# A change to a kernel

A Trainium2 kernel in raw Bass. Each change is traced through the code before it is run; then its result is given, and at the end why.

## The inputs

From the reference program:

~~~python
D_MODEL = 2048
BATCH = 1
SEQ = 512
DEPTH = 2
DEC_BATCH = 8
DEC_SEQ = 16
PAST_LEN = 128
CHUNK = 64
N_A_LAYERS = DEPTH // 2
N_B_LAYERS = DEPTH - N_A_LAYERS
MIX_WIDTH = (3 * D_MODEL) // 4
MEM_WIDTH = D_MODEL // 4
MEM_HEADS = 4
MEM_HEAD_DIM = MEM_WIDTH // MEM_HEADS
N_MEM = 256
SSM_GROUP = 16
SSM_GROUPS = MIX_WIDTH // SSM_GROUP
SSM_STATE = 64
SB_HEAD_DIM = 128
SB_HEADS = MIX_WIDTH // SB_HEAD_DIM
SB_BLOCK = 128
IN_WIDTH = 2 * MIX_WIDTH + 2 * MEM_WIDTH
OUT_WIDTH = MIX_WIDTH + MEM_WIDTH
EPS = 1e-6
DT_MIN = 1e-3
DT_MAX = 1e-1
kernel_name = 'yoco_s5_stickbreaking_stream_step'
~~~

The reference program's inputs, by name, type and shape:

~~~text
x_prompt: float32 [1, 512, 2048]
x_sample: float32 [8, 16, 2048]
cache_k: float32 [8, 128, 12, 128]
cache_v: float32 [8, 128, 12, 128]
cache_mem_k: float32 [2, 8, 256, 4, 128]
cache_mem_v: float32 [2, 8, 256, 4, 128]
state_ssm: float32 [1, 8, 96, 64, 2]
mem_prompt: float32 [1, 256, 2048]
w_in_a: float32 [1, 2048, 4096]
w_out_a: float32 [1, 2048, 2048]
g_pre_a: float32 [1, 2048]
g_post_a: float32 [1, 2048]
ssm_lam_re: float32 [1, 96, 64]
ssm_lam_im: float32 [1, 96, 64]
ssm_log_dt: float32 [1, 96]
ssm_b_re: float32 [1, 96, 64, 16]
ssm_b_im: float32 [1, 96, 64, 16]
ssm_c_re: float32 [1, 96, 16, 64]
ssm_c_im: float32 [1, 96, 16, 64]
ssm_d: float32 [1, 96, 16]
w_glu: float32 [1, 1536, 1536]
b_glu: float32 [1, 1536]
g_kv: float32 [2048]
w_kv: float32 [2048, 3072]
w_in_b: float32 [1, 2048, 4096]
w_out_b: float32 [1, 2048, 2048]
g_pre_b: float32 [1, 2048]
g_post_b: float32 [1, 2048]
w_mem_k: float32 [2, 2048, 512]
w_mem_v: float32 [2, 2048, 512]
~~~

## The kernel

This version passes the check below. Parts that the changes do not touch are left out, as marked.

~~~python
from contextlib import ExitStack
import math
import concourse.bass as bass
from concourse import mybir
F32 = mybir.dt.float32
F32R = mybir.dt.float32r
I32 = mybir.dt.int32
ALU = mybir.AluOpType
ACT = mybir.ActivationFunctionType
AX = mybir.AxisListType
ds = bass.ds
P = 128
D = 2048
KT = D // P
SEQ, NB, DSEQ = 512, 8, 16
NT = SEQ // P + 1
TOK = NT * P
HALF = TOK // 2
MIX, MEMW = 1536, 512
MIXB = MIX // P
NBLK = (2 * MIX + 2 * MEMW) // P
MH, NM = 4, 256
# ... lines 23 to 31 left out
BATCHES = PAIRS // JB
CW = 256
RW = 512
# ... lines 35 to 40 stand in the diff
PARAMS_AT = (4, 6, 8, 10, 12)
SINES, POWERS = 13, (15, 17)
WL_AT = 208 * 1024 - 64
class Order:
    def __init__(self, eng, sem):
        self.eng, self.sem, self.n, self.start = eng, sem, 0, None
# ... lines 47 to 50 left out
    def count(self):
        return self.n if self.start is None else self.start[1] * self.start[2] + self.n
    def wait(self):
        self.eng.wait_ge(self.sem, self.count())
# ... lines 55 to 61 left out
def build(nc, io, out, scr):
    with ExitStack() as ctx:
        def sb(name, shape, dt=F32):
            return ctx.enter_context(nc.sbuf_tensor(name, shape, dt))
        def sem(name):
            return ctx.enter_context(nc.semaphore(name))
        ctx.enter_context(nc.allow_non_contiguous_dma(reason="small tables and states"))
        XH, XL = sb("XH", [P, KT, TOK], F32R), sb("XL", [P, KT, TOK], F32R)
        WH = sb("WH", [P, RING, 1024], F32R)
        WL = nc.alloc_sbuf_tensor_at("WL", [P, RING, 1024], F32R, offset=WL_AT)
        RAW = nc.alloc_sbuf_tensor_at("RAW", [P, RING, 1024], F32, offset=WL_AT)
        EST = sb("EST", [P, 2, TOK])
        ident, tri, ones = sb("ident", [P, P]), sb("tri", [P, P]), sb("ones", [P, P])
        vec = sb("vec", [P, 64])
        ss, rstd, nhalf = sb("ss", [P, 32]), sb("rstd", [P, 32]), sb("nhalf", [P, NT])
        marks = sb("marks", [1, 40])
        FN = 22688
        FA = sb("FA", [P, FN])
        PS = ctx.enter_context(nc.psum_tensor("PS", [P, 8, 512], F32))
        def place(shapes, at=0):
            views = []
            for shape in shapes:
                n = int(math.prod(shape))
                v = FA[:, at:at + n]
                names = "abcde"[:len(shape)]
                if len(shape) > 1:
                    v = v.rearrange("p (" + " ".join(names) + ") -> p " + " ".join(names),
                                    **{names[k]: shape[k] for k in range(len(shape))})
                views.append(v)
                at += n
            assert at <= FN, at
            return views
# ... lines 94 to 97 left out
        phases = {}
        at = 0
        for name, w, kts, cw, gcol, chunks, upc in (
                ("mem", None, 2, RW, None, 4, 8),
                ("in_a", io["w_in_a"][0], 4, CW, 0, 16, 4),
                ("glu", io["w_glu"][0], 3, CW, None, 6, 4),
                ("out_a", io["w_out_a"][0], 2, RW, None, 4, 8),
                ("kv", io["w_kv"], 2, RW, 16, 6, 8),
# ... lines 106 to 112 left out
        for ph in phases.values():
            TABLE += [(ph, k) for c in range(ph.chunks) for k in range(ph.upc)]
        def wview(t, slot, ph):
            return t[:, slot, 0:ph.kts * ph.cw].rearrange("p (k c) -> p k c", k=ph.kts)
        s_ld = [sem(f"weights_loaded{k}") for k in range(RING)]
        s_wh, s_wl, s_wu = sem("weights_high"), sem("weights_low"), sem("weights_used")
        def load_unit(eng, ph, U, k, src):
            slot = k % RING
            if not (isinstance(U, int) and U < RING):
                eng.wait_ge(s_wu, U - RING + 1)
            eng.dma_start(wview(RAW, slot, ph), src).then_inc(s_ld[slot], 16)
        def split_high(eng, ph, U, k):
            slot = k % RING
            eng.wait_ge(s_ld[slot], (U - slot) * (16 // RING) + 16)
            if ph.gcol is None:
                n = ph.kts * ph.cw
                eng.activation(WH[:, slot, 0:n], RAW[:, slot, 0:n], ACT.Copy).then_inc(s_wh, 1)
            else:
                for kt in range(ph.kts):
                    g = ph.gcol + (k % ph.upc) * ph.kts + kt
                    ins = eng.activation(wview(WH, slot, ph)[:, kt, :], wview(RAW, slot, ph)[:, kt, :], ACT.Copy,
                                         scale=vec[:, g:g + 1])
                ins.then_inc(s_wh, 1)
        def split_low(eng, ph, U, k):
            slot = k % RING
            eng.wait_ge(s_wh, U + 1)
            n = ph.kts * ph.cw
            if ph.gcol is None:
                eng.tensor_tensor(WL[:, slot, 0:n], RAW[:, slot, 0:n], WH[:, slot, 0:n].bitcast(F32),
                                  ALU.subtract).then_inc(s_wl, 1)
            else:
                for kt in range(ph.kts):
                    g = ph.gcol + (k % ph.upc) * ph.kts + kt
                    ins = eng.scalar_tensor_tensor(
                        out=wview(WL, slot, ph)[:, kt, :], in0=wview(RAW, slot, ph)[:, kt, :],
                        scalar=vec[:, g:g + 1], in1=wview(WH, slot, ph)[:, kt, :].bitcast(F32),
                        op0=ALU.mult, op1=ALU.subtract)
                ins.then_inc(s_wl, 1)
        def ahead(split, eng, ph, U, k):
            if isinstance(U, int):
                if U + LEAD < UNITS:
                    nph, nk = TABLE[U + LEAD]
                    split(eng, nph, U + LEAD, nk)
            else:
                split(eng, ph, U + LEAD, (k + LEAD) % ph.upc)
        def three(pe, acc, wh, wl, xh, xl, first, last):
            pe.matmul(acc, wh, xh, start=first, stop=False)
            pe.matmul(acc, wh, xl, start=False, stop=False)
            return pe.matmul(acc, wl, xh, start=False, stop=last)
        s_memset = sem("constants_set")
        s_vecd, s_vect, s_vec = sem("vector_rows_loaded"), sem("vector_rows_turned"), sem("vectors_ready")
# ... lines 164 to 173 stand in the diff
        s_par, s_parT, s_parE = sem("params_loaded"), sem("params_turned"), sem("params_copied")
# ... lines 175 to 185 stand in the diff
             (JB * (STEPS + 1) * GH,), (2, JB, STEPS + 1, GH), (2, JB, 2, GH), (G,), (6, 2, JB), (2 * JB,)])
        def x_rows(t):
            if t < NT - 1:
                return io["x_prompt"][0, P * t:P * t + P, :]
            return io["x_sample"].rearrange("b i d -> (b i) d")
# ... lines 191 to 217 left out
        def ssm_params2(dve, mine, part):
# ... lines 219 to 250 left out
            else:
# ... lines 252 to 257 left out
                dve.tensor_scalar(rc, ra, -1.0, math.pi / 2, ALU.mult, ALU.add).then_inc(s_trig, 1)
# ... lines 259 to 285 left out
        def complex_product(eng, mine, dst, a, b, t, ready=None):
            tt = eng.tensor_tensor
            mine(tt(dst[0], a[0], b[0], ALU.mult))
            mine(tt(t, a[1], b[1], ALU.mult))
            mine.wait()
            mine(tt(dst[0], dst[0], t, ALU.subtract))
            mine.wait()
            mine(tt(dst[1], a[0], b[1], ALU.mult))
            mine(tt(t, a[1], b[0], ALU.mult))
            mine.wait()
            if ready is not None:
                tt(dst[1], dst[1], t, ALU.add).then_inc(ready, 1)
                return
            mine(tt(dst[1], dst[1], t, ALU.add))
            mine.wait()
        def ssm_params_pool(pool, mine):
            pool.wait_ge(s_pw, 1)
            def both(a, b):
                return PW[:, a:b, 0, :], PW[:, a:b, 1, :]
# ... lines 305 to 307 left out
            complex_product(pool, mine, both(2, 3), both(1, 2), both(1, 2), t[:, 0:1, :])
            complex_product(pool, mine, both(3, 5), both(1, 3), repeated(both(2, 3), 2), t[:, 0:2, :])
            complex_product(pool, mine, both(5, 9), both(1, 5), repeated(both(4, 5), 4), t[:, 0:4, :])
            q = tuple(CPT(k).unsqueeze(1).broadcast_to([P, 8, PAIRS]) for k in (16, 17))
            back = tuple(PW[:, 7::-1, k, :] for k in range(2))
            complex_product(pool, mine, both(9, 17), back, q, t)
            mine(pool.tensor_copy(PW[:, 17, :, :], PW[:, 8, :, :]))
            mine.wait()
            for k in range(17, 22):
                complex_product(pool, mine, both(k + 1, k + 2), both(k, k + 1), both(k, k + 1), t[:, 0:1, :])
        def ssm_pool(pool, mine, i):
            pool.wait_ge(s_cT, i + 1)
            pool.wait_ge(s_memset, 1)
            for q in range(2):
                for j, name in enumerate(("ssm_c_re", "ssm_c_im")):
                    src = io[name][0].rearrange("(x j q) h p -> x q j h p", q=2, j=JB)[ds(i, 1), q].rearrange("o j h p -> (o j) h p")
                    pool.dma_start(CR[:, j, q * ST:q * ST + ST], src).then_inc(s_crd, 16)
            src = io["state_ssm"][0].rearrange("b (x j q) p r -> x b j (q p r)", q=2, j=JB)[ds(i, 1)].rearrange("o b j f -> (o b) j f")
            pool.dma_start(SR[0:64, :], src).then_inc(s_crd, 16)
            for j, name in enumerate(("ssm_b_re", "ssm_b_im")):
                src = io[name][0].rearrange("(x j q) p h -> x (q p) j h", q=2, j=JB)[ds(i, 1)].rearrange("o m j h -> (o m) j h")
                pool.dma_start(BR[:, j, :, :], src).then_inc(s_brd, 16)
            mine(pool.tensor_copy(PB[:], PW[:, :, :, ds(i * JB, JB)]))
            mine.wait()
            pool.wait_ge(s_brd, i * 32 + 32)
            pool.wait_ge(s_wvT, i + 1)
            pool.wait_ge(s_bb, i + 1)
# ... lines 335 to 338 left out
            complex_product(pool, mine, (BV[:, 0], BV[:, 1]), b, qa, t, s_bv)
# ... lines 340 to 356 left out
        def ssm_pe(pe, ph, i):
# ... lines 358 to 375 left out
            def products_v(part):
# ... lines 377 to 381 left out
                for j in range(4):
                    jj = 4 * part + j
                    for r in range(2):
                        c = r * 2 * NC
                        ins = pe.matmul(PS[:, 4 + j, c:c + 2 * NC], WV[:, (r * JB + jj) * P:(r * JB + jj + 1) * P],
                                        U[:, 2 * jj:2 * jj + 2, :].rearrange("p q c -> p (q c)"), start=(r == 0), stop=True,
                                        skip_group_check=True)
# ... lines 389 to 494 left out
        def ssm_dve(dve, mine, i):
            tt = dve.tensor_tensor
            def level(lv):
# ... lines 498 to 508 left out
                mine(tt(t[2], t[2], t[3], ALU.add))
                mine.wait()
                for k in range(2):
                    new = W[:, k, :, s:PC]
                    mine(tt(new, new, t[2 * k], ALU.add))
                mine.wait()
            def tables():
                mine(dve.tensor_copy(KA[:], PW[:, 17:23, :, ds(i * JB, JB)]))
                mine(dve.tensor_copy(DTS[:], DT[:, ds(i * 2 * JB, 2 * JB)]))
                mine.wait()
            def first():
                dve.wait_ge(s_Ve, i * 2 + 2)
                level(0)
# ... lines 522 to 565 left out
            def late():
                for x, n in ((0, 6), (1, 6), (2, 4)):
                    dve.wait_ge(s_y, i * 3 + 4 + x)
                    o = YS[:, 6 * x:6 * x + n, :]
                    tt(o, o, PS[:, 4 + x, 0:n * NC].rearrange("p (g c) -> p g c", c=NC), ALU.add).then_inc(s_ye, 1)
# ... lines 571 to 585 left out
        ROWS = [("K", 0, 0), ("V", -1, 1)] + [("K", b, (b + 1) % 3) for b in range(1, NB + 1)] + \
# ... lines 587 to 594 left out
        def layer_wait(eng, l, name, count):
            eng.wait_ge(mm[name], l * PER_LAYER[name] + count)
        SRC = ("in_a", "in_b")
        DST = ("out_a", "out_b")
# ... lines 599 to 607 left out
        def mem_pe(pe, l, place_):
            for kind, t in [(k, t) for q, k, t in MEM_STEPS if q == place_]:
                if kind in "KP":
# ... lines 611 to 615 left out
                    if kind == "K":
                        layer_wait(pe, l, f"rows{SLOT['K', t]}", 16 * NTH["K", t])
                        src = MROWS[:, SLOT["K", t]]
                        tiles = [[src[:, mt, h * P:h * P + P] for h in range(MH)] for mt in range(2)]
                    else:
                        layer_wait(pe, l, "probs", t + 1)
                        tiles = [[MPR[:, h, mt * P:mt * P + P] for h in range(MH)] for mt in range(2)]
# ... lines 623 to 637 left out
                elif kind == "s":
# ... lines 639 to 641 left out
                    for mt in range(2):
                        for h in range(MH):
                            ins = pe.matmul(stream_cols(PS[:, 4 + mt, h * P:h * P + P], t), KTM(t + 1)[:, h, mt * P:mt * P + P],
                                            stream_cols(MQ[:, h, SEQ:TOK], t), start=(t == 0 and h == 0), stop=True,
                                            skip_group_check=True)
# ... lines 647 to 773 left out
        def mem_pool(pool, l, then):
            for n, (kind, b, slot) in enumerate(ROWS):
                if n == 1:
                    pool.dma_start(QRAW if l == 0 else MQ[:], scr[SRC[l]][2 * MIXB:2 * MIXB + MH].rearrange("k p n -> p k n")).then_inc(mm["q_loaded"], 16)
                    pool.dma_start(MS[:], scr[SRC[l]][2 * MIXB + MH:NBLK].rearrange("k p n -> p k n")).then_inc(mm["g_loaded"], 16)
                if n == 4:
                    then()
                last = [y for y in ROWS[:n] if y[2] == slot][-1:]
                if slot >= 3:
                    last = [("s", NB - 1, 0)]
# ... lines 784 to 794 left out
                pool.dma_start(MROWS[:, slot], src.rearrange("(t p) h d -> p t (h d)", p=P)).then_inc(mm[f"rows{slot}"], 16)
# ... lines 796 to 801 left out
        F_Y, F_A, F_B = 0, MIXB, MIXB + KT
        ORDER_A = list(range(MIXB, KT)) + list(range(MIXB))
        GATE_BLOCKS = [0, 1, 8, 9, 10, 11]
        ORDER_B = [0, 1, 2, 3, 4, 5, 8, 9, 10, 11, 6, 7, 12, 13, 14, 15]
        def branch(k):
            return AM[:, k, :] if k < MIXB else MQ[:, k - MIXB, :]
        def fill_views(first, k):
            xh, xl, e = XH[:, k, :], XL[:, k, :], branch(k)
            if first == F_A and k < MIXB:
                xh, xl, e = natural(xh), natural(xl), by_step(e)
            return xh, xl, e
        def fill_high(act, first, k):
            xh, xl, e = fill_views(first, k)
            act.activation(xh, e, ACT.Copy).then_inc(s_fh, 1)
        def fill_low(dve, first, n, k):
            xh, xl, e = fill_views(first, k)
            dve.wait_ge(s_fh, first + n + 1)
            dve.tensor_tensor(xl, e, xh.bitcast(F32), ALU.subtract).then_inc(s_fl, 1)
        s_osq = [sem(f"out_squared{l}") for l in range(2)]
        s_osum, s_x1, s_x1st = sem("out_summed"), sem("residual_ready"), sem("x1_stored")
# ... lines 822 to 881 left out
        def loop_wait(pool, s, count):
            count = pool.snap(pool.to_reg(count))
            pool.wait_ge(s_memset, 1)
            pool.wait_ge(s, count)
        def sb_pool(pool, mine, i):
            for r in range(2):
# ... lines 888 to 899 left out
                for src, ready, done in ((SP_, s_sp, s_spm), (WT, s_w, s_wm)):
                    loop_wait(pool, ready, h * 3 + 3)
# ... lines 902 to 905 left out
                    loop_wait(pool, mine.sem, mine.count())
# ... lines 907 to 909 left out
        def sb_act(act, i, r):
            h = i * 2 + r
            def turn():
# ... lines 913 to 915 left out
                act.dma_start(QR[:], scr["in_b"][ds(h, 1)].rearrange("o p n -> (o p) n")).then_inc(s_q, 16)
# ... lines 917 to 935 left out
            def output():
# ... lines 937 to 942 left out
                act.dma_start(scr["out_b"][ds(h, 1)].rearrange("o p n -> (o p) n"), OS[:]).then_inc(s_ost, 16)
            return turn, softplus, exponential, output
        s_ab = sem("magnitudes")
        def sb_dve(dve, mine, i, r):
            h = i * 2 + r
            def softplus():
                dve.wait_ge(s_t, h + 1)
                for x in range(3):
                    dve.scalar_tensor_tensor(out=SP_[:, x, :], in0=PS[:, 4 + x, :], scalar=0.0, in1=TP[:, x, :],
                                             op0=ALU.max, op1=ALU.add).then_inc(s_sp, 1)
# ... lines 953 to 957 left out
                dve.tensor_tensor(SUM0[:, P:], SP_[:, 1, P:3 * P], SUM1[:], ALU.add).then_inc(s_sum, 1)
# ... lines 959 to 994 left out
        def unit_stationary(pe, ph, U, k, n, between=None):
            pe.wait_ge(s_wl, U + 1)
            pe.wait_ge(s_wh, U + 1)
            wh, wl = wview(WH, k % RING, ph), wview(WL, k % RING, ph)
            for q in range(4):
# ... lines 1000 to 1002 left out
                if k == 0 and not (isinstance(n, int) and n == 0):
                    pe.wait_ge(s_ev[ph.name], 4 * n - 3 + q)
                for kt in range(ph.kts):
                    last = k == ph.upc - 1 and kt == ph.kts - 1
                    x = (slice(None), k * ph.kts + kt, slice(h * HALF, h * HALF + HALF))
                    w = (slice(None), kt, slice(m * P, m * P + P))
                    ins = three(pe, PS[:, q, 0:HALF], wh[w], wl[w], XH[x], XL[x], k == 0 and kt == 0, last)
                if q == 3:
# ... lines 1011 to 1023 stand in the diff
                for kt in range(ph.kts):
                    xh, xl = XH[:, k * ph.kts + kt, P * t:P * t + P], XL[:, k * ph.kts + kt, P * t:P * t + P]
                    first, last = k == 0 and kt == 0, k == ph.upc - 1 and kt == ph.kts - 1
                    pe.matmul(PS[:, bank + t, :], xh, wh[:, kt, :], start=first, stop=False)
                    pe.matmul(PS[:, bank + t, :], xh, wl[:, kt, :], start=False, stop=False)
                    ins = pe.matmul(PS[:, bank + t, :], xl, wh[:, kt, :], start=False, stop=last)
                if t == tiles - 1:
                    ins.then_inc(s_wu, 1)
                elif k == ph.upc - 1:
                    ins.then_inc(s_bank[ph.name], 1)
        def bank_full(eng, ph, n, q, banks):
            if q == banks - 1:
                eng.wait_ge(s_wu, ph.upc * n + ph.first + ph.upc)
            else:
# ... lines 1038 to 1043 stand in the diff
            for j in range(4):
                kt = 4 * kg + j
                ins = pe.transpose(PS[:, turn_bank(x), j * P:(j + 1) * P], row[:, kt * P:(kt + 1) * P], ident[:])
            ins.then_inc(s_xt, 1)
        def turn_rows(pe, r, row):
            for kg in range(4):
                turn_group(pe, 4 * r + kg, kg, row)
        def turned_view(v, r, kg):
            v = v[:, 4 * kg:4 * kg + 4, :]
            if r < 2:
                return v[:, :, P * r:P * r + P]
            if r < 7:
# ... lines 1056 to 1062 stand in the diff
            act.activation(turned_view(XH, r, kg), bank_view(r, x), ACT.Copy).then_inc(s_xh, 1)
        def group_low(dve, x, r, kg):
            dve.wait_ge(s_xh, x + 1)
            dve.tensor_tensor(turned_view(XL, r, kg), bank_view(r, x), turned_view(XH, r, kg).bitcast(F32),
                              ALU.subtract).then_inc(s_xl, 1)
        def turned_high(act, r):
            for kg in range(4):
                group_high(act, 4 * r + kg, r, kg)
        def turned_low(dve, r):
            for kg in range(4):
                group_low(dve, 4 * r + kg, r, kg)
        def stage_out(act, ph, n, q, banks, stage, width, bank):
            bank_full(act, ph, n, q, banks)
            act.activation(stage, PS[:, bank + q, 0:width], ACT.Copy).then_inc(s_ev[ph.name], 1)
        def rows_squared(act, src, col, done, junk):
            if done:
# ... lines 1079 to 1090 stand in the diff
            def memory_quarter(kg):
                pe.wait_ge(s_memd[kg], 32)
                for r in range(2):
                    turn_group(pe, 2 * kg + r, kg, MEMROWS[r])
            ph = phases["mem"]
            memory_quarter(0)
            memory_quarter(1)
            for U in range(4 * ph.upc):
                n, k = U // ph.upc, U % ph.upc
                if U < ph.upc and k % 2 == 0:
                    pe.wait_ge(s_xl, k + 2)
# ... lines 1102 to 1104 left out
                if U == 2:
                    pe.wait_ge(s_vecd, 64)
                    pe.wait_ge(s_xl, 8)
# ... lines 1108 to 1115 left out
            for t in range(NT):
                pe.wait_ge(s_row, t + 1)
                turn_rows(pe, t + 2, XROWS[t])
            ph = phases["in_a"]
            pe.wait_ge(s_xl, 28)
            pe.wait_ge(s_ev["mem"], 8)
# ... lines 1122 to 1127 left out
            def chunks_with_memory(ph, l):
                for n in range(13, 16):
                    for k in range(ph.upc):
                        at = ((n - 13) * 3 + k) * 4
                        unit_stationary(pe, ph, ph.upc * n + ph.first + k, k, n, (lambda q: mem_pe(pe, l, at + q)) if k < 3 else None)
# ... lines 1133 to 1135 left out
            pe.wait_ge(s_ev["in_a"], 64)
            ph = phases["glu"]
            pe.wait_ge(s_fl, F_Y + MIXB)
# ... lines 1139 to 1158 stand in the diff
            with pe.Fori(0, BATCHES) as i:
                first, second = sb_pe(pe, i, 0), sb_pe(pe, i, 1)
# ... lines 1161 to 1165 left out
                    unit_stationary(pe, ph, (i * 2 + 1 + x // 4) * 4 + ph.first + x % 4, x % 4, n)
                second[3]()
# ... lines 1168 to 1174 stand in the diff
            def store_memory(n, t):
                if n:
                    act.wait_ge(s_st["mem"][t], 16 * n)
                stage_out(act, phases["mem"], n, t, 2, EST[:, t, 0:RW], RW, 2 * (n % 2))
                act.wait_ge(s_ev["mem"], 2 * n + t + 1)
                dst = out["mem_k_prompt" if n % 2 == 0 else "mem_v_prompt"][n // 2, 0].rearrange("m h d -> m (h d)")
                act.dma_start(dst[P * t:P * t + P, :], EST[:, t, 0:RW]).then_inc(s_st["mem"][t], 16)
            def memory_quarter(kg):
# ... lines 1183 to 1189 left out
            for U in range(ph.first, ph.first + 4 * ph.upc):
# ... lines 1191 to 1196 left out
                if U in ROW_AT:
                    t = ROW_AT.index(U)
                    act.dma_start(XROWS[t], x_rows(t)).then_inc(s_rowd[t], 16)
# ... lines 1200 to 1216 left out
            def store_blocks(name, n, col, q):
# ... lines 1218 to 1223 left out
                act.activation(EST[:, m, h * HALF:h * HALF + HALF], PS[:, q, 0:HALF], ACT.Copy).then_inc(s_ev[name], 1)
                if h == 1:
                    act.wait_ge(s_ev[name], n * 4 + q + 1)
# ... lines 1227 to 1246 left out
            for n in range(13, 16):
                for k in range(ph.upc):
# ... lines 1249 to 1258 left out
                    if n == 15 and k:
                        act.wait_ge(s_wu, U)
# ... lines 1261 to 1266 left out
            for n in range(ph.chunks):
                for k in range(ph.upc):
                    ahead(split_high, act, ph, ph.upc * n + ph.first + k, k)
                    if n == 0 and k == 0:
                        layer_wait(act, 0, "gated", NT)
                        act.wait_ge(s_wu, ph.first)
                        for kb in range(MIXB, KT):
                            fill_high(act, F_A, kb)
                    if n == ph.chunks - 1 and k:
                        act.wait_ge(s_wu, ph.upc * n + ph.first + k)
# ... lines 1277 to 1285 left out
                for q in range(4):
# ... lines 1287 to 1289 left out
                    bank_full(act, ph, n, q, 4)
                    act.activation(SG[:, m, h * HALF:h * HALF + HALF], PS[:, q, 0:HALF], ACT.Sigmoid,
                                   bias=vec[:, 48 + 2 * n + m:49 + 2 * n + m]).then_inc(s_ev["glu"], 1)
# ... lines 1293 to 1318 stand in the diff
                    ahead(split_high, act, ph, ph.upc * n + ph.first + k, k)
                for t in range(NT):
                    if not (isinstance(n, int) and n == 0):
                        act.wait_ge(s_kvst[t], n * 16)
                    bank_full(act, ph, n, t, NT)
                    act.activation(KV_STAGE[:, t, :], PS[:, t, :], ACT.Copy).then_inc(s_ev["kv"], 1)
                for t in range(NT):
                    act.wait_ge(s_ev["kv"], n * NT + t + 1)
                    dst = out[f"{name}_prompt"][0].rearrange("l h d -> l (h d)")[P * t:P * t + P] if t < NT - 1 else \
                        out[f"{name}_sample"].rearrange("b i h d -> (b i) (h d)")
                    act.dma_start(dst[:, ds(col, RW)], KV_STAGE[:, t, :]).then_inc(s_kvst[t], 16)
# ... lines 1330 to 1345 left out
            def load_gate(j):
                act.dma_start(GB1[:], scr["in_b"][MIXB + GATE_BLOCKS[j]]).then_inc(s_gb_ld, 16)
            for m in range(2):
                act.wait_ge(s_st["in_b"][m], 208)
            for n in range(13, 16):
                for k in range(ph.upc):
# ... lines 1352 to 1366 left out
                    if n == 15 and k:
                        act.wait_ge(s_wu, U)
                        for x in ORDER_B[0:4] if k == 1 else ORDER_B[4:6] if k == 2 else ORDER_B[6:10]:
                            fill_high(act, F_B, x)
                for q in range(4):
                    m, h = q // 2, slice(q % 2 * HALF, q % 2 * HALF + HALF)
                    bank_full(act, ph, n, q, 4)
# ... lines 1374 to 1377 left out
            layer_wait(act, 1, "gated", NT)
            act.wait_ge(s_wu, phases["out_b"].first)
# ... lines 1380 to 1385 stand in the diff
            def memory_quarter(kg):
                for r in range(2):
                    group_low(dve, 2 * kg + r, r, kg)
            ph = phases["mem"]
            memory_quarter(0)
            split_low(dve, ph, 0, 0)
            memory_quarter(1)
            split_low(dve, ph, 1, 1)
            def row_normalised(t):
                dve.wait_ge(s_rs, t + 1)
                dve.tensor_scalar(XROWS[t], XROWS[t], rstd[:, t:t + 1], None, ALU.mult).then_inc(s_row, 1)
# ... lines 1397 to 1437 left out
            for n in range(ph.chunks):
                for k in range(ph.upc):
# ... lines 1440 to 1443 left out
                    if n == ph.chunks - 1 and k:
                        for kb in range(3 * k - 3, 3 * k):
                            fill_low(dve, F_A, 4 + kb, kb)
                for m in range(2):
# ... lines 1448 to 1452 left out
                    mine.wait()
                    dve.wait_ge(s_ev["glu"], 4 * n + 2 * m + 2)
# ... lines 1455 to 1490 stand in the diff
            chunk(ph, 5)
            ph = phases["in_b"]
            chunk(ph, 0)
            with dve.Fori(0, BATCHES) as i:
# ... lines 1495 to 1498 left out
            for n in range(13, 16):
                for k in range(ph.upc):
# ... lines 1501 to 1518 left out
                    if n == 15 and k:
                        for x in range(4) if k == 1 else range(4, 6) if k == 2 else range(6, 10):
                            fill_low(dve, F_B, x, ORDER_B[x])
                for q in range(4):
                    m, h, kb = q // 2, slice(q % 2 * HALF, q % 2 * HALF + HALF), 2 * (n - 12) + q // 2
                    dve.wait_ge(s_gsq, 4 * (n - 13) + q + 1)
                    dve.tensor_tensor(EST[:, m, h], PS[:, q, 0:HALF], EST[:, m, h], ALU.mult).then_inc(s_ev["in_b"], 1)
                    dve.wait_ge(s_ev["in_b"], 4 * n + q + 1)
                    dve.tensor_tensor(AM[:, kb, h], AM[:, kb, h], EST[:, m, h], ALU.mult).then_inc(s_gq, 1)
            for x in range(10, KT):
# ... lines 1529 to 1534 stand in the diff
            mine = Order(pool, s_pool)
            mine(pool.memset(ident[:], 0.0))
            mine(pool.memset(nhalf[:], -0.5))
# ... lines 1538 to 1540 left out
            mine(pool.affine_select(out=ident[:], in_=ident[:], compare_op=ALU.not_equal, fill=1.0, base=0,
                                    pattern=[[-1, P]], channel_multiplier=1))
            mine(pool.affine_select(out=tri[:], in_=tri[:], compare_op=ALU.is_ge, fill=0.0, base=0,
# ... lines 1544 to 1551 left out
            pool.dma_start(PRL[0:48, :], io["ssm_log_dt"][0].rearrange("(j q) -> j q", q=2)).then_inc(s_par, 16)
            pool.dma_start(DRW[0:G, :], io["ssm_d"][0]).then_inc(s_par, 16)
            pool.memset(BB[:], 0.0).then_inc(s_zero, 1)
# ... lines 1555 to 1566 stand in the diff
            with pool.Fori(0, BATCHES) as i:
                mine.enter(i, POOL_SSM)
# ... lines 1569 to 1582 left out
            for kb in range(MIXB):
                if kb >= 2:
                    pool.wait_ge(s_gm, kb - 1)
# ... lines 1586 to 1601 stand in the diff
            with pool.Fori(0, BATCHES) as i:
                mine.enter(i, 4)
                sb_pool(pool, mine, i)
# ... lines 1605 to 1608 left out
            def load_heads():
                for k in range(2):
                    pool.dma_start(AM[:, 6 * k:6 * k + 6, :], scr["out_b"][6 * k:6 * k + 6].rearrange("k p n -> p k n")).then_inc(s_am[k], 16)
# ... lines 1612 to 1626 stand in the diff
_OUTS = [("y_prompt", (1, SEQ, D)), ("y_sample", (NB, DSEQ, D)), ("k_prompt", (1, SEQ, HEADS, P)), ("v_prompt", (1, SEQ, HEADS, P)),
         ("k_sample", (NB, DSEQ, HEADS, P)), ("v_sample", (NB, DSEQ, HEADS, P)), ("ssm_prompt", (1, 1, G, ST, 2)),
         ("ssm_sample", (1, NB, G, ST, 2)), ("mem_k_prompt", (2, 1, NM, MH, P)), ("mem_v_prompt", (2, 1, NM, MH, P))]
_SCRATCH = [("in_a", (NBLK, P, TOK)), ("in_b", (NBLK, P, TOK)), ("y", (G, GH, TOK)), ("lags", (G, GH, P)),
            ("out_a", (KT, P, TOK)), ("out_b", (KT, P, TOK)), ("x1", (TOK, D))]
def kernel(**inputs):
# ... lines 1633 to 1643 left out
    scr = {name: nc.dram_tensor(f"scratch_{name}", shape, F32, kind="Internal").ap() for name, shape in _SCRATCH}
# ... lines 1645 to 1647 left out
~~~

## The check

Each version is built for the chip and then run in the instruction-level simulator with its race detector on. The run must end, and the outputs must be finite and agree with the reference within bounds. A version can fail by a data race, a semaphore race, a deadlock, NaN or inf, wrong values, a read of memory that it has not written, or a refusal by the build. The simulator fills memory that was never written with NaN and refuses most reads of bytes that still belong to an earlier tile.

## Change 1, to the kernel above

~~~diff
--- before.py
+++ after.py
@@ -35,6 +35,7 @@
 LEAD = 2
 RING = 4
 NPW = 23
+NRES = 4
 ROW_AT = (0, 5, 10, 15, 20)
 SQUARES = (4, 9, 14, 19, 24)
 NORMALISED = (8, 13, 18, 23, 28)
@@ -164,10 +165,11 @@
         s_act, s_dve, s_pool = sem("scalar_steps"), sem("vector_steps"), sem("gpsimd_steps")
         s_rowd = [sem(f"row_loaded{k}") for k in range(NT)]
         s_memd = [sem(f"memory_quarter_loaded{k}") for k in range(4)]
-        s_resd = [sem(f"residual_loaded{k}") for k in range(3)]
+        s_resd = [sem(f"residual_loaded{k}") for k in range(NRES)]
         s_row = sem("row_normalised")
         s_xt, s_xh, s_xl = sem("rows_turned"), sem("turned_high"), sem("turned_low")
         s_sq, s_rs = sem("squares_summed"), sem("rstd_ready")
+        s_rso, s_rsx, s_dg = sem("out_rstd_ready"), sem("x1_rstd_ready"), sem("x1_scale_diagonal")
         s_bank = {n: sem(f"bank_full_{n}") for n in phases}
         s_ev = {n: sem(f"bank_emptied_{n}") for n in phases}
         s_st = {n: [sem(f"stage_stored_{n}{k}") for k in range(2)] for n in ("mem", "in_a", "in_b")}
@@ -175,11 +177,11 @@
         s_zero = sem("zeros_set")
         s_trig, s_sin, s_pw = sem("angles_ready"), sem("sines_ready"), sem("powers_ready")
         ROW, JUNK, ROW_ = place([(2, D), (D,), (2, D)])
-        OUTROW, GB, JUNK2, ss4, RES_ = place([(NT, D), (D,), (RW,), (2, NT, 4), (D,)], at=2 * D)
+        OUTROW, GB, JUNK2, ss4, RES_, RES4, DIAGS = place([(NT, D), (D,), (RW,), (2, NT, 4), (D,), (D,), (2, P)], at=2 * D)
         XROW5, = place([(D,)], at=FN - D)
         MEMROWS = [ROW[:, 0], ROW[:, 1]]
         XROWS = [ROW_[:, 0], ROW_[:, 1], XROW5, ROW[:, 0], ROW[:, 1]]
-        RES = [ROW[:, 0], ROW[:, 1], RES_]
+        RES = [ROW[:, 0], ROW[:, 1], RES_, RES4]
         (U, CR, SR, CTH, W, FS, FO, KDS, BVT, TZ, HPZ, PW, PB, BR, BV, TMP, CP, BB, DT, KA, DTS) = place(
             [(2 * JB, NC), (2, P), (2 * P,), (384,), (2, JB, NC), (2, NB + 1, JB), (2 * P,), (JB, P), (2 * JB * P,),
              (2 * JB, P), (2, 2, JB, NC), (NPW, 2, PAIRS), (NPW, 2, JB), (2, JB, GH), (2, JB, STEPS, GH),
@@ -1011,13 +1013,15 @@
                     ins.then_inc(s_wu, 1)
                 elif k == ph.upc - 1:
                     ins.then_inc(s_bank[ph.name], 1)
-        def unit_moving(pe, ph, U, k, n, tiles, fill=None, bank=0, sets=1):
+        def unit_moving(pe, ph, U, k, n, tiles, fill=None, bank=0, sets=1, ready=None):
             pe.wait_ge(s_wl, U + 1)
             pe.wait_ge(s_wh, U + 1)
             wh, wl = wview(WH, k % RING, ph), wview(WL, k % RING, ph)
             for t in range(tiles):
                 if k == 0 and not (isinstance(n, int) and n < sets):
                     pe.wait_ge(s_ev[ph.name], tiles * n - tiles * sets + 1 + t)
+                if ready:
+                    ready(t)
                 if fill and t == 0:
                     first, order = fill
                     pe.wait_ge(s_fl, first + 1 + max(order.index(k * ph.kts + x) for x in range(ph.kts)))
@@ -1038,6 +1042,20 @@
                 eng.wait_ge(s_bank[ph.name], (banks - 1) * n + q + 1)
         def turn_bank(x):
             return 5 + x % 3
+        def turn_x1(pe, t):
+            pe.wait_ge(s_dg, t + 1)
+            for kg in range(4):
+                if kg < 3 and t:
+                    pe.wait_ge(s_xl, 28 + 4 * (t - 1) + kg + 1)
+                elif kg == 3:
+                    pe.wait_ge(s_ev["out_a"], 3 * NT + t + 1)
+                for j in range(4):
+                    kt = 4 * kg + j
+                    ins = pe.matmul(PS[:, x1_bank(t, kg), j * P:(j + 1) * P], OUTROW[:, t, kt * P:(kt + 1) * P], DIAGS[:, t % 2, :],
+                                    start=True, stop=True, skip_group_check=True)
+                ins.then_inc(s_xt, 1)
+        def x1_bank(t, kg):
+            return 5 + kg if kg < 3 else t
         def turn_group(pe, x, kg, row):
             if x >= 3:
                 pe.wait_ge(s_xl, x - 2)
@@ -1056,7 +1074,7 @@
                 return v.rearrange("p k (s c) -> p k s c", s=STEPS)[:, :, :, 16 * (r - 2):16 * (r - 2) + 16]
             return v[:, :, P * (r - 7):P * (r - 7) + P]
         def bank_view(r, x):
-            v = PS[:, turn_bank(x), :].rearrange("p (k m) -> p k m", k=4)
+            v = PS[:, x1_bank(r - 7, x % 4) if r >= 7 else turn_bank(x), :].rearrange("p (k m) -> p k m", k=4)
             return v if r < 2 or r >= 7 else v.rearrange("p k (c s) -> p k s c", s=STEPS)
         def group_high(act, x, r, kg):
             act.wait_ge(s_xt, x + 1)
@@ -1079,12 +1097,12 @@
                 act.wait_ge(s_sq, done)
             act.activation(junk, src, ACT.Square, accum_out=ss[:, col:col + 1]).then_inc(s_sq, 1)
         s_yout = sem("y_rows_stored")
-        def inverse_rms(pool, order, k, summed, count, n=1):
+        def inverse_rms(pool, order, k, summed, count, ready):
             pool.wait_ge(summed, count)
-            a = slice(k, k + n)
+            a = slice(k, k + 1)
             order(pool.tensor_scalar(rstd[:, a], ss[:, a], 1.0 / D, EPS, ALU.mult, ALU.add))
             order.wait()
-            pool.tensor_tensor(rstd[:, a], rstd[:, a], nhalf[:, 0:n], ALU.pow).then_inc(s_rs, n)
+            pool.tensor_tensor(rstd[:, a], rstd[:, a], nhalf[:, 0:1], ALU.pow).then_inc(ready, 1)
         @block.tensor
         def _(pe):
             pe.wait_ge(s_memset, 1)
@@ -1139,20 +1157,46 @@
             chunk(ph, 0)
             with pe.Fori(1, ph.chunks) as i:
                 chunk(ph, i)
-            def row_chunks(ph, fill=None):
+            def row_chunks(ph, fill=None, ready=None, last=0):
                 for k in range(ph.upc):
-                    unit_moving(pe, ph, ph.first + k, k, 0, NT, fill)
-                with pe.Fori(1, ph.chunks) as i:
+                    unit_moving(pe, ph, ph.first + k, k, 0, NT, fill, ready=ready if k == 0 else None)
+                with pe.Fori(1, ph.chunks - last) as i:
                     for k in range(ph.upc):
                         unit_moving(pe, ph, ph.upc * i + ph.first + k, k, i, NT)
+            def last_chunk(ph, then=None):
+                n = ph.chunks - 1
+                U = ph.first + ph.upc * n
+                for k in range(RING):
+                    unit_moving(pe, ph, U + k, k, n, NT)
+                for t in range(NT):
+                    for k in range(RING, ph.upc):
+                        if t == 0:
+                            pe.wait_ge(s_wl, U + k + 1)
+                            pe.wait_ge(s_wh, U + k + 1)
+                        wh, wl = wview(WH, k % RING, ph), wview(WL, k % RING, ph)
+                        for kt in range(ph.kts):
+                            xh, xl = XH[:, k * ph.kts + kt, P * t:P * t + P], XL[:, k * ph.kts + kt, P * t:P * t + P]
+                            pe.matmul(PS[:, t, :], xh, wh[:, kt, :], start=False, stop=False)
+                            pe.matmul(PS[:, t, :], xh, wl[:, kt, :], start=False, stop=False)
+                            ins = pe.matmul(PS[:, t, :], xl, wh[:, kt, :], start=False, stop=k == ph.upc - 1 and kt == ph.kts - 1)
+                        if t == NT - 1:
+                            ins.then_inc(s_wu, 1)
+                        elif k == ph.upc - 1:
+                            ins.then_inc(s_bank[ph.name], 1)
+                    if then:
+                        then(t)
             pe.wait_ge(s_ev["glu"], 24)
-            row_chunks(phases["out_a"], (F_A, ORDER_A))
-            pe.wait_ge(s_ev["out_a"], 20)
-            for t in range(NT):
-                pe.wait_ge(s_row, NT + t + 1)
-                turn_rows(pe, 7 + t, RES[t % 3])
-            pe.wait_ge(s_xl, 48)
-            row_chunks(phases["kv"])
+            row_chunks(phases["out_a"], (F_A, ORDER_A), last=1)
+            def x1_between(t):
+                if t >= 2:
+                    turn_x1(pe, t - 2)
+            def x1_ready(t):
+                if t == NT - 1:
+                    turn_x1(pe, NT - 1)
+                pe.wait_ge(s_xl, 28 + 4 * t + 4)
+            last_chunk(phases["out_a"], x1_between)
+            turn_x1(pe, 3)
+            row_chunks(phases["kv"], ready=x1_ready)
             pe.wait_ge(s_ev["kv"], 30)
             ph = phases["in_b"]
             chunk(ph, 0)
@@ -1168,7 +1212,8 @@
             pe.wait_ge(s_oe, 26)
             chunks_with_memory(ph, 1)
             pe.wait_ge(s_ev["in_b"], 64)
-            row_chunks(phases["out_b"], (F_B, ORDER_B))
+            row_chunks(phases["out_b"], (F_B, ORDER_B), last=1)
+            last_chunk(phases["out_b"])
         @block.scalar
         def _(act):
             mine = Order(act, s_act)
@@ -1293,26 +1338,43 @@
             for kb in range(9, MIXB):
                 act.wait_ge(s_gm, kb + 1)
                 fill_high(act, F_A, kb)
+            def out_square(l, n, t):
+                ph = phases[DST[l]]
+                bank_full(act, ph, n, t, NT)
+                if n or t:
+                    act.wait_ge(s_osq[l], NT * n + t)
+                act.activation(JUNK2[:], PS[:, t, :], ACT.Square, accum_out=ss4[:, l, t, n:n + 1]).then_inc(s_osq[l], 1)
             def out_rows_squared(l):
                 ph = phases[DST[l]]
                 for n in range(ph.chunks):
-                    for k in range(ph.upc):
+                    for k in range(ph.upc if n < ph.chunks - 1 else ph.upc - LEAD):
                         ahead(split_high, act, ph, ph.upc * n + ph.first + k, k)
-                    for t in range(NT):
-                        bank_full(act, ph, n, t, NT)
-                        if n or t:
-                            act.wait_ge(s_osq[l], NT * n + t)
-                        act.activation(JUNK2[:], PS[:, t, :], ACT.Square, accum_out=ss4[:, l, t, n:n + 1]).then_inc(s_osq[l], 1)
-            out_rows_squared(0)
+                    if n < ph.chunks - 1:
+                        for t in range(NT):
+                            out_square(l, n, t)
             def x1_squared(t):
                 act.wait_ge(s_x1, t + 1)
-                rows_squared(act, OUTROW[:, t, :], 10 + t, NT + t, RES[t % 3])
+                rows_squared(act, OUTROW[:, t, :], 10 + t, NT + t, RES[t % NRES])
+            def next_unit(k):
+                split_high(act, phases["kv"], phases["kv"].first + k, k)
+            out_rows_squared(0)
+            out_square(0, 3, 0)
             x1_squared(0)
+            out_square(0, 3, 1)
+            out_square(0, 3, 2)
             x1_squared(1)
-            for t in range(NT):
-                turned_high(act, 7 + t)
-                if t + 2 < NT:
-                    x1_squared(t + 2)
+            turned_high(act, 7)
+            x1_squared(2)
+            out_square(0, 3, 3)
+            turned_high(act, 8)
+            x1_squared(3)
+            out_square(0, 3, 4)
+            next_unit(0)
+            turned_high(act, 9)
+            x1_squared(4)
+            next_unit(1)
+            turned_high(act, 10)
+            turned_high(act, 11)
             ph = phases["kv"]
             def kv_chunk(n, name, col):
                 for k in range(ph.upc):
@@ -1380,6 +1442,8 @@
             for x in ORDER_B[10:]:
                 fill_high(act, F_B, x)
             out_rows_squared(1)
+            for t in range(NT):
+                out_square(1, 3, t)
         @block.vector
         def _(dve):
             mine = Order(dve, s_dve)
@@ -1455,36 +1519,62 @@
                     dve.tensor_tensor(AM[:, kb, :], AM[:, kb, :], SG[:, m, :], ALU.mult).then_inc(s_gm, 1)
             for kb in range(9, MIXB):
                 fill_low(dve, F_A, 4 + kb, kb)
+            def out_row(l, n, t):
+                ph = phases[DST[l]]
+                dve.wait_ge(s_osq[l], NT * n + t + 1)
+                c = slice(n * RW, n * RW + RW)
+                dve.tensor_tensor(OUTROW[:, t, c], PS[:, t, :], GB[:, c], ALU.mult).then_inc(s_ev[ph.name], 1)
+                if n == ph.chunks - 1:
+                    k = NT + 2 * NT * l + t
+                    dve.tensor_reduce(ss[:, k:k + 1], ss4[:, l, t:t + 1, :], AX.X, ALU.add).then_inc(s_osum, 1)
             def out_rows(l):
                 ph = phases[DST[l]]
                 for n in range(ph.chunks):
-                    for k in range(ph.upc):
+                    for k in range(ph.upc if n < ph.chunks - 1 else ph.upc - LEAD):
                         ahead(split_low, dve, ph, ph.upc * n + ph.first + k, k)
                     if n == 0:
                         dve.wait_ge(s_gb, 16 * (l + 1))
-                    for t in range(NT):
-                        dve.wait_ge(s_osq[l], NT * n + t + 1)
-                        c = slice(n * RW, n * RW + RW)
-                        dve.tensor_tensor(OUTROW[:, t, c], PS[:, t, :], GB[:, c], ALU.mult).then_inc(s_ev[ph.name], 1)
-                k = NT + 2 * NT * l
-                dve.tensor_reduce(ss[:, k:k + NT], ss4[:, l], AX.X, ALU.add).then_inc(s_osum, 1)
+                    if n < ph.chunks - 1:
+                        for t in range(NT):
+                            out_row(l, n, t)
             def residual(l, t):
-                v = NT * l + t
-                dve.wait_ge(s_rs, 5 + 10 * l + t + 1)
-                dve.wait_ge(s_resd[v % 3], 16 * (v // 3 + 1))
-                dve.wait_ge(s_ev[DST[l]], 20)
+                dve.wait_ge(s_rso, NT * l + t + 1)
+                slot = t % NRES
+                dve.wait_ge(s_resd[slot], 32 * l + 16 * (t // NRES + 1) if slot == 0 else 16 * (l + 1))
+                dve.wait_ge(s_ev[DST[l]], 15 + t + 1)
                 k = 5 + 10 * l + t
-                dve.scalar_tensor_tensor(out=OUTROW[:, t, :], in0=OUTROW[:, t, :], scalar=rstd[:, k:k + 1], in1=RES[v % 3],
+                dve.scalar_tensor_tensor(out=OUTROW[:, t, :], in0=OUTROW[:, t, :], scalar=rstd[:, k:k + 1], in1=RES[slot],
                                          op0=ALU.mult, op1=ALU.add).then_inc(s_x1, 1)
+            def diagonal(t):
+                dve.wait_ge(s_rsx, t + 1)
+                if t >= 2:
+                    dve.wait_ge(s_xt, 28 + 4 * (t - 1))
+                dve.tensor_scalar(DIAGS[:, t % 2, :], ident[:], rstd[:, 10 + t:11 + t], None, ALU.mult).then_inc(s_dg, 1)
+            def next_unit(k):
+                split_low(dve, phases["kv"], phases["kv"].first + k, k)
             out_rows(0)
+            out_row(0, 3, 0)
             residual(0, 0)
+            out_row(0, 3, 1)
+            diagonal(0)
             residual(0, 1)
-            for t in range(NT):
-                dve.wait_ge(s_rs, 10 + t + 1)
-                dve.tensor_scalar(RES[t % 3], OUTROW[:, t, :], rstd[:, 10 + t:11 + t], None, ALU.mult).then_inc(s_row, 1)
-                turned_low(dve, 7 + t)
-                if t + 2 < NT:
-                    residual(0, t + 2)
+            out_row(0, 3, 2)
+            residual(0, 2)
+            diagonal(1)
+            turned_low(dve, 7)
+            out_row(0, 3, 3)
+            residual(0, 3)
+            diagonal(2)
+            turned_low(dve, 8)
+            out_row(0, 3, 4)
+            diagonal(3)
+            next_unit(0)
+            residual(0, 4)
+            turned_low(dve, 9)
+            turned_low(dve, 10)
+            diagonal(4)
+            next_unit(1)
+            turned_low(dve, 11)
             ph = phases["kv"]
             with dve.Fori(0, 5) as i:
                 chunk(ph, i)
@@ -1529,6 +1619,7 @@
                 fill_low(dve, F_B, x, ORDER_B[x])
             out_rows(1)
             for t in range(NT):
+                out_row(1, 3, t)
                 residual(1, t)
         @block.gpsimd
         def _(pool):
@@ -1555,12 +1646,12 @@
             prime_ssm(pool)
             for k, (s, n) in enumerate(((s_oe, 2), (s_kt, 4), (s_qt, 1), (s_z, 1), (s_o, 2), (s_ost, 16))):
                 pool.memset(marks[0:1, 20 + k:21 + k], 0.0).then_inc(s, n)
-            inverse_rms(pool, mine, 0, s_sq, 1)
-            inverse_rms(pool, mine, 1, s_sq, 2)
-            inverse_rms(pool, mine, 2, s_sq, 3)
+            inverse_rms(pool, mine, 0, s_sq, 1, s_rs)
+            inverse_rms(pool, mine, 1, s_sq, 2, s_rs)
+            inverse_rms(pool, mine, 2, s_sq, 3, s_rs)
+            inverse_rms(pool, mine, 3, s_sq, 4, s_rs)
+            inverse_rms(pool, mine, 4, s_sq, 5, s_rs)
             ssm_params_pool(pool, mine)
-            inverse_rms(pool, mine, 3, s_sq, 4)
-            inverse_rms(pool, mine, 4, s_sq, 5)
             pool.wait_ge(s_xt, 4 * (NT + 2))
             pool.memset(TZ[:], 0.0).then_inc(s_zero, 1)
             pool.memset(HPZ[:], 0.0).then_inc(s_zero, 1)
@@ -1586,16 +1677,26 @@
                 pool.dma_start(GT[:, kb % 2, :], scr["in_a"][MIXB + kb]).then_inc(s_gt[kb % 2], 16)
             pool.wait_ge(s_fl, F_B)
             pool.dma_start(GB[:], io["g_post_a"].broadcast_to([P, D])).then_inc(s_gb, 16)
-            for t in range(3):
+            for t in range(NRES):
                 pool.dma_start(RES[t], x_rows(t)).then_inc(s_resd[t], 16)
-            inverse_rms(pool, mine, NT, s_osum, 1, NT)
-            for t in range(NT):
+            def out_root(l, t):
+                inverse_rms(pool, mine, NT + 2 * NT * l + t, s_osum, NT * l + t + 1, s_rso)
+            def x1_root(t):
                 pool.wait_ge(s_x1, t + 1)
                 pool.dma_start(scr["x1"][P * t:P * t + P, :], OUTROW[:, t, :]).then_inc(s_x1st, 16)
-                inverse_rms(pool, mine, 10 + t, s_sq, NT + t + 1)
-                if t + 3 < NT:
-                    pool.wait_ge(s_xt, 4 * (8 + t))
-                    pool.dma_start(RES[t], x_rows(t + 3)).then_inc(s_resd[t], 16)
+                inverse_rms(pool, mine, 10 + t, s_sq, NT + t + 1, s_rsx)
+                if t + NRES < NT:
+                    pool.dma_start(RES[t], x_rows(t + NRES)).then_inc(s_resd[t], 16)
+            out_root(0, 0)
+            x1_root(0)
+            out_root(0, 1)
+            out_root(0, 2)
+            x1_root(1)
+            x1_root(2)
+            out_root(0, 3)
+            x1_root(3)
+            out_root(0, 4)
+            x1_root(4)
             pool.wait_ge(s_x1st, 80)
             for t in range(NT):
                 pool.wait_ge(s_kvst[t], 96)
@@ -1612,15 +1713,13 @@
             mem_pool(pool, 1, load_heads)
             pool.wait_ge(s_fl, F_B + KT)
             pool.dma_start(GB[:], io["g_post_b"].broadcast_to([P, D])).then_inc(s_gb, 16)
-            for t in range(3):
-                v = NT + t
-                pool.dma_start(RES[v % 3], scr["x1"][P * t:P * t + P, :]).then_inc(s_resd[v % 3], 16)
-            inverse_rms(pool, mine, 3 * NT, s_osum, 2, NT)
+            for t in range(NRES):
+                pool.dma_start(RES[t], scr["x1"][P * t:P * t + P, :]).then_inc(s_resd[t], 16)
             for t in range(NT):
+                out_root(1, t)
                 pool.wait_ge(s_x1, NT + t + 1)
-                if t + 3 < NT:
-                    v = NT + t
-                    pool.dma_start(RES[v % 3], scr["x1"][P * (t + 3):P * (t + 4), :]).then_inc(s_resd[v % 3], 16)
+                if t + NRES < NT:
+                    pool.dma_start(RES[t], scr["x1"][P * (t + NRES):P * (t + NRES + 1), :]).then_inc(s_resd[t], 16)
                 dst = out["y_prompt"][0, P * t:P * t + P, :] if t < NT - 1 else out["y_sample"].rearrange("b i d -> (b i) d")
                 pool.dma_start(dst, OUTROW[:, t, :]).then_inc(s_yout, 16)
             pool.wait_ge(s_yout, 16 * NT)
~~~

### Trace

1. Hunks in order:
- `NRES = 4`; `s_resd` grows to four; `s_rso`, `s_rsx`, `s_dg` are new.
- `RES4` and `DIAGS` enter FA.
- `unit_moving` gains `ready`.
- `turn_x1` and `x1_bank` use banks 5, 6, 7 and t; `bank_view` follows.
- `inverse_rms` handles one column and takes its semaphore.
- PE: `last_chunk`, `x1_between`, `x1_ready`.
- ACT: `out_square`, interleaved with `x1_squared`, `turned_high`, `next_unit`.
- DVE: `out_row` with a per-row reduce, `diagonal`, new order.
- Pool: two early roots moved; `out_root`, `x1_root`; four residual slots in both layers.

2. Space. From 4096: OUTROW 10240 gives 14336, GB 16384, JUNK2 16896, ss4 (40) 16936, RES_ 18984, RES4 21032, DIAGS (256) 21288. FN is 22688, and FA itself does not grow. XROW5 starts at 20640, so RES4 and DIAGS cross it. The x rows were turned long before: `in_a` waits `s_xl` 28. The RES4 load follows `pool.wait_ge(s_fl, F_B)`, after all 28 fill_low instructions. Some other FA placements (AM, MQ, KV_STAGE) are left out; the printed fills reading AM and MQ are finished by that wait.

3. Could the matmul with a diagonal give the wrong matrix? Stationary is OUTROW[tok, channel], moving is diag[tok, tok']. The result is [channel, tok'] = OUTROW[tok', channel]·rstd, the turned normalised row. Both operands are fp32 in SBUF and the output is fp32 in PSUM. Each of four 128-column products starts and stops itself; clearing the bank's bits does not erase finished neighbours, as the Trainium skill's PSUM page states of `first_mm`.

4. Ring in `last_chunk`. Units 0..3 run over all tiles, each raising `s_wu`. Units 4..7 then need slots 0..3 together. Loads wait for `s_wu` at U-3, met by units 0..3. ACT and DVE split with k = 0..5, that is units 2..7, before any `out_square(0, 3, 0)` or `out_row(0, 3, 0)`. Is the dropped k = 6, 7 work replaced? `next_unit(0)` and `next_unit(1)` split kv units 0 and 1 in order. Their loads need out_a units 4 and 5 done, which happens at t = 4; ACT reaches `next_unit(0)` after `out_square(0, 3, 4)`. In layer b nothing follows unit 7.

5. Bank counts. Chunk 3's tiles 0..3 raise `s_bank` to 13..16; `bank_full` asks 4·3+q+1, equal. Tile 4 uses `s_wu` at first+32, raised by k = 7 at t = 4. `unit_moving` with n = 3 waits `s_ev` 15-5+1+t = 11+t, the emptying of chunk 2. `Fori(1, 3)` runs chunks 1 and 2, so none repeats.

6. Could turned x1 overwrite XH that out_a still reads? X(0) comes after tile 2's matmuls. Tile 0's reads (units 0..3, then 4..7) precede it in PE order, and matmuls complete in program order on PE. `group_high` waits `s_xt` 29, so XH columns 0:128 are free. X1 follows tile 3, X2 and X3 follow tile 4, X4 comes inside kv unit 0 at t = 4. Each tile is touched only after its last out_a read.

7. Banks. `s_xl` starts at 28. X(t), kg < 3, waits 28+4(t-1)+kg+1: the preceding row's low read of the same bank. For kg = 3, bank t waits `s_ev["out_a"]` 15+t+1; that DVE read waited `s_osq`, so ACT has also left. Kv tile t rewrites bank t after `pe.wait_ge(s_xl, 28 + 4 * t + 4)`. That wait also proves XH and XL for the tile. For t = 0, banks 5..7 have no explicit wait; their earlier mixer readers precede the "gated" wait and fills that PE waits on. Some of those lines are left out, so this rests on the visible fill chain. `bank_view` for r = 7, kg = 2: x = 30, 30 % 4 = 2, bank 7, agreeing with the writer.

8. DIAGS reuse. `diagonal(2)` waits `s_xt` 32, X0 finished; t = 3 waits 36; t = 4 waits 40. X(t) waits `s_dg` t+1. OUTROW for PE is ordered through `s_x1`, `s_rsx`, then `s_dg`.

9. Residuals. Slot 0 values are 16, 32 in layer a and 48, 64 in layer b; the formula gives 16, 32, 32+16, 32+32. Slots 1..3 give 16 and 32. ACT writes junk into RES[t % 4] after `s_x1` t+1. The reload of slot 0 follows `inverse_rms(..., s_sq, 6)`, so junk is written and x1 row 0 computed. In layer b there is no junk; the reload waits `s_x1` 6. The DVE read of OUTROW waits `s_ev` 15+t+1, covering its own last write of that row.

10. Root columns. `out_root` uses 5+10l+t with `s_osum` 5l+t+1; `residual` reads that column with `s_rso` 5l+t+1. The reduce `ss4[:, l, t:t+1, :]` to one column waits `s_osq` 15+t+1. `x1_root` uses column 10+t and `s_sq` 6+t; `rows_squared` waits 5+t first. Remaining printed `s_rs` waits need at most 5.

11. Deadlock, run through the four queues:
- DVE row 0, then pool root 0, residual 0, ACT square 0, x1_root(0), diagonal 0. ACT squares tiles 1 and 2 between, so rows 1 and 2 proceed.
- Pool's x1_root(1) needs `s_sq` 7; ACT does that before turned_high(7).
- X0 needs diagonal 0 and `s_ev` 16. Turned_high(7), x1_squared(2), then out_square(3). X0 does not need row 3, so PE reaches tile 3.
- Pool x1_root(2), out_root(0, 3); residual 3; diagonal 2 needs X0; turned_low(8) needs X1, whose diagonal 1 is done.
- Row 4 needs x1_squared(3) passed: `s_x1` 4 is given by residual 3. Diagonal 3 needs X1.
- X2 needs diagonal 2 and turned_low(8). Residual 4 needs x1_root(3), out_root(0, 4) and resd 32.
- X4 stands behind kv tiles 0..3, needing `s_xl` 44 from turned_low(10), issued before diagonal 4. Kv unit 0 needs next_unit(0), earlier on both engines; kv unit 1 comes after X4, and next_unit(1) needs no X4.

No cycle is found. In layer b the order root, residual, store is the same per tile on pool and DVE.

12. Moved early roots: pool now waits `s_sq` 5 before `ssm_params_pool`. Does the fifth square need PW powers from pool? The printed rows are loaded by ACT, squared there and scaled by DVE; `s_pw` arrives from the other side. Some ACT and DVE mem-phase lines are left out, but no printed one there waits on pool's powers, and TZ and HPZ are set after both in either order.

13. x1 stores: pool still waits `s_x1st` 80 before layer b reads scr["x1"] into RES. OUTROW is unchanged after each store starts, until layer b.

14. No fault appears. The riskiest access is turned XH/XL overwriting tiles while out_a's last chunk runs; tile-major order in `last_chunk`, with `then(t)` turning row t-2, closes it. The omitted placements and mem-phase waits leave a residual risk. The forecast is a pass.

Verdict before the run: it passes the check (chance of passing: 87 in 100).

### Result

The version failed with a data race.

~~~text
RaceCondition: Single-core race (core 0)
READ(FA) without proper synchronization with prior op WRITE(FA) which is Pool instruction #76, but this READ is only synchronized with Pool instructions through #51.
Prior Instruction I-11375 :  PL TensorCopy wait:S[gpsimd_steps]>=35 out=[dt.float32@FA_set+13168:[[22688, 128], [1, 96]]] in=[dt.float32@FA_set+12304:[[22688, 128], [1, 96]]]  update:S[gpsimd_steps]++1
Current Instruction I-9898 : DVE TensorCopy out=[dt.float32@FA_set+20480:[[22688, 128], [1, 96]]] in=[dt.float32@FA_set:R[DVE_tmp_9905][[22688, 128], [48, 12], [1, 8]]]  update:S[vector_steps]++1
~~~

## Trying a fix

The message names a DVE TensorCopy whose source has 12 runs of 8 elements: `KA[:]` from `PW[:, 17:23, :, ds(i * JB, JB)]` in `tables()`. The prior write is Pool's copy of `PW[:, 8, :, :]` into `PW[:, 17, :, :]`: 13168 - 12304 = 864, nine powers of 96 elements. `tables()` has no wait on Pool. Before the change the fifth `s_rs` increment came after `ssm_params_pool`, so DVE's `row_normalised(4)`, waiting for 5, also ordered the powers. The change moved root 4 ahead; its completion is likely Pool #51, before write #76. Step 12 checked only whether the fifth square needs powers. A repair must put the powers before an event DVE already waits for. Returning root 4 alone supplies that without a semaphore, and orders powers 18 to 22 too.

~~~diff
--- before.py
+++ after.py
@@ -1651,6 +1651,6 @@
             inverse_rms(pool, mine, 2, s_sq, 3, s_rs)
             inverse_rms(pool, mine, 3, s_sq, 4, s_rs)
+            ssm_params_pool(pool, mine)
             inverse_rms(pool, mine, 4, s_sq, 5, s_rs)
-            ssm_params_pool(pool, mine)
             pool.wait_ge(s_xt, 4 * (NT + 2))
             pool.memset(TZ[:], 0.0).then_inc(s_zero, 1)
~~~

Each `complex_product` in `ssm_params_pool` ends with `mine.wait()`, so root 4 raises `s_rs` to 5 only after every power has landed. Step counts and column order stay the same. Root 3 remains early; a left-out DVE access that relied on the fourth `s_rs` for the powers would race, but it would likely have run before the reported read. The main risk is a later fault in the reordered out_a tail, which the first race may have hidden. Chance of passing: 84 in 100.

The patched version passed the check.

The run confirms that Pool's powers before root 4 end the race; the patched version was not run on a chip. The patch cures the fault but gives up the change's early fifth root. Root 3 stays early, and its forecast guessed at left-out lines. "A repair must put the powers before an event DVE already waits for" is too strong: a new semaphore raised after the last power, with a wait in `tables()`, would also supply the order.

## Why change 1 failed

The deciding rule is in the Trainium skill's page "Trainium Architecture — The Big Picture": engines run independently, and unsynchronised access to the same memory is a real hazard. Before the change these lines were protected only indirectly. The waits inside `ssm_params_pool` finished the powers before root 4 could raise `s_rs`, and DVE's wait for that increment carried the order to `tables()`. A chip could read stale powers in the failing version. Whether its timing would ever expose this is not run.

The trace in hindsight. Step 12 went wrong. It looked at the moved calls and asked "Does the fifth square need PW powers from pool?", which tests only for a cycle. It never asked what the old position of those two calls had proved to waiters. Step 10 likewise noted that the remaining `s_rs` waits "need at most 5", checking the count but not what the fifth increment stood behind. Step 14's "No fault appears" rests on that gap and is false.

The printed code showed it. `dve.wait_ge(s_rs, t + 1)` in `row_normalised` reaches 5 for the last row, and `tables()` opens with its read of `PW[:, 17:23, :, ...]`, with no wait before it in that function. Searching for cross-engine readers of PW would have found it. The lines that call `tables()` and `row_normalised` are left out, so that no other wait covering the powers lies between them is known from the message and the patched run. The patched version puts root 4 behind the powers again and leaves root 3 early.

The riskiest access named in step 14, the XH/XL overwrite, was not what the message reports.

To carry over. When a semaphore increment moves ahead of other work on its engine, list what that work reads and writes, and check that every conflicting access on another engine which relied on the increment is still ordered after that work.
